# A change to a kernel

A Trainium2 kernel in Tile. Each change is traced through the code before it is run; then its result is given, and at the end why.

## The inputs

From the reference program:

~~~python
D_MODEL = 1024
BATCH = 1
SEQ = 1024
DEPTH = 2
CHUNK = 64
N_META = 16
N_MIXERS = 2
N_FOX = (DEPTH + 1) // 2
N_RWKV = DEPTH // 2
D_INNER = D_MODEL
FOX_HEAD_DIM = 64
FOX_HEADS = D_INNER // FOX_HEAD_DIM
Q_BLOCK = 128
FOX_IN = 4 * D_INNER + FOX_HEADS
RWKV_HEAD = 64
RWKV_HEADS = D_INNER // RWKV_HEAD
LORA_W = 64
LORA_A = 64
RWKV_IN = 4 * D_INNER + LORA_W + LORA_A
NORM_EPS = 1e-6
GN_EPS = 64e-5
DECAY_SCALE = math.exp(-0.5)
kernel_name = 'fox_rwkv7_meta_hybrid'
_drawn_inputs = setup_inputs
def setup_inputs(seed: int = 0) -> dict:
    key = jax.random.key(seed)
    ks = jax.random.split(key, 20)
    f32 = jnp.float32
    D = D_MODEL
    nrm = lambda kk, shape, s: jax.random.normal(kk, shape, f32) * s
    return {
        'x': nrm(ks[0], (BATCH, SEQ, D), 1.0),
        'meta_tokens': nrm(ks[1], (N_META, D), 1.0),
        'norm_pre': 1.0 + nrm(ks[2], (DEPTH, D), 0.02),
        'norm_post': 1.0 + nrm(ks[3], (DEPTH, D), 0.02),
        'fox_w_in': nrm(ks[4], (N_FOX, D, FOX_IN), D ** -0.5),
        'fox_b_f': jax.random.uniform(ks[5], (N_FOX, FOX_HEADS), f32, 1.0, 5.0),
        'fox_w_out': nrm(ks[6], (N_FOX, D_INNER, D), D_INNER ** -0.5),
        'rwkv_w_in': nrm(ks[7], (N_RWKV, D, RWKV_IN), D ** -0.5),
        'rwkv_mu': jax.random.uniform(ks[8], (N_RWKV, RWKV_IN), f32, 0.0, 1.0),
        'rwkv_w0': -0.5 + nrm(ks[9], (N_RWKV, D_INNER), 0.5),
        'rwkv_w_up': nrm(ks[10], (N_RWKV, LORA_W, D_INNER), 0.5 * LORA_W ** -0.5),
        'rwkv_a0': nrm(ks[11], (N_RWKV, D_INNER), 0.1),
        'rwkv_a_up': nrm(ks[12], (N_RWKV, LORA_A, D_INNER), 0.5 * LORA_A ** -0.5),
        'rwkv_k_k': 0.85 + nrm(ks[13], (N_RWKV, D_INNER), 0.05),
        'rwkv_k_a': 1.0 + nrm(ks[14], (N_RWKV, D_INNER), 0.05),
        'rwkv_r_k': nrm(ks[15], (N_RWKV, RWKV_HEADS, RWKV_HEAD), 0.1),
        'rwkv_ln_w': 1.0 + nrm(ks[16], (N_RWKV, D_INNER), 0.02),
        'rwkv_ln_b': nrm(ks[17], (N_RWKV, D_INNER), 0.02),
        'rwkv_w_out': nrm(ks[18], (N_RWKV, D_INNER, D), D_INNER ** -0.5),
    }
def setup_inputs(seed=0):
    import zlib
    import numpy as np
    out = dict(_drawn_inputs(seed))
    spreads = {}
    factors = {}
    for name, (base, spread) in spreads.items():
        noise = np.random.default_rng([zlib.crc32(name.encode()), seed]).standard_normal(out[name].shape)
        drawn = base * np.exp(spread * noise) if base else spread * noise
        out[name] = __import__('jax').numpy.asarray(drawn.astype(out[name].dtype))
    for name, factor in factors.items():
        out[name] = (out[name] * factor).astype(out[name].dtype)
    return out
~~~

## The kernel

This version passes the check below. Parts that the changes do not touch are left out, as marked.

~~~python
import math
from contextlib import ExitStack
import concourse.bass as bass
import concourse.tile as tile
from concourse import mybir
from concourse._compat import with_exitstack
from concourse.masks import make_identity
F32 = mybir.dt.float32
F32R = mybir.dt.float32r
AF = mybir.ActivationFunctionType
ALU = mybir.AluOpType
AX = mybir.AxisListType
PSUM = bass.MemoryType.PSUM
P = 128
D = 1024
KT = D // P
META = 16
SEQ = 1024
L = SEQ + META
NT = (L + P - 1) // P
LP = NT * P
NH = 16
HD = 64
NP = NH // 2
NORM_EPS = 1e-6
GN_EPS = 64e-5
DECAY = math.exp(-0.5)
NEG = -1.0e30
FCH = ((0, 384), (384, 384), (768, 272))
HV = ((0, 528, 48, ((0, 5), (5, 4))), (528, 512, 0, ((0, 4), (4, 4))))
MB = 5
MC = 9
LAG = 2
QCH = ((0, 256), (256, 256), (512, 256), (768, 272))
def drive(*streams):
    live = [[g, float(total), 0.0] for g, total in streams if g is not None]
    while live:
        live.sort(key=lambda s: s[2] / s[1])
        s = live[0]
        try:
            next(s[0])
            s[2] += 1
        except StopIteration:
            live.pop(0)
def seq(*gens):
    for g in gens:
        yield from g
def run(*gens):
    for _ in seq(*gens):
        pass
@with_exitstack
def fox_rwkv_kernel(
# ... lines 53 to 56 left out
    rwkv_k_a, rwkv_r_k, rwkv_ln_w, rwkv_ln_b, rwkv_w_out,
    out, dbg=None,
):
    nc = tc.nc
    pe, act, dve, pool, sp = nc.tensor, nc.scalar, nc.vector, nc.gpsimd, nc.sync
    dram = ctx.enter_context(tc.tile_pool(name="dram", bufs=1, space=bass.MemoryType.DRAM))
    h1_dram = dram.tile([L, D], F32, tag="h1", name="h1")
    zf_dram = dram.tile([NP, P, L], F32, tag="zf", name="zf")
    zr_dram = dram.tile([NP, P, SEQ], F32, tag="zr", name="zr")
    const = ctx.enter_context(tc.tile_pool(name="const", bufs=1, reuse_waits="tile"))
    ident = const.tile([P, P], F32, tag="ident", name="ident")
    make_identity(nc, ident)
    act.preload_act_table_set("natural_log_exp_and_others")
    eps_t = const.tile([P, 1], F32, tag="eps", name="eps")
    pool.memset(eps_t, NORM_EPS)
    ones = const.tile([P, P], F32, tag="ones", name="ones")
    pool.memset(ones, 1.0)
    zeros = const.tile([P, P], F32, tag="zeros", name="zeros")
    pool.memset(zeros, 0.0)
    wp = ctx.enter_context(tc.tile_pool(name="w", bufs=2, reuse_waits="tile"))
    def tok(i):
        return min(P, L - i * P)
    def rstd_of(pool_, ss, n, tag):
        r = pool_.tile([P, 1], F32, tag=tag, name=tag)
        act.activation(r[:n], ss[:n], AF.Ln, bias=eps_t[:n], scale=1.0 / D)
        act.activation(r[:n], r[:n], AF.Exp, scale=-0.5)
        return r
    def u_tile(tiles, banks, small, h, n, gB, parts):
        sq, un = tiles
        ss = small.tile([P, 1], F32, tag="ss", name="ss")
# ... lines 87 to 89 left out
        for half in range(2):
            pt = banks[half]()
            for j in range(4):
                k = half * 4 + j
                pe.transpose(pt[:, j, :n], un[:n, k * P : (k + 1) * P], ident[:n, :n])
            ks = slice(half * 4, half * 4 + 4)
            for a, b, dst in parts:
                hi, lo = dst(0, ks), dst(1, ks)
                act.activation(hi, pt[:, :, a:b], AF.Copy)
                dve.tensor_tensor(out=lo, in0=pt[:, :, a:b], in1=hi.bitcast(F32), op=ALU.subtract)
    def bcast_row(row_ap):
        return row_ap.partition_broadcast(P)
    def load_w(w_in, col, name):
        hi = wp.tile([P, KT, P], F32R, tag="whi", name="whi")
        lo = wp.tile([P, KT, P], F32R, tag="wlo", name="wlo")
        wv = w_in[0, :, col : col + P].rearrange("(k p) f -> p k f", p=P)
        for k0 in range(0, KT, 4):
            ks = slice(k0, k0 + 4)
            raw = wp.tile([P, 4, P], F32, tag="wraw", name="wraw")
            sp.dma_start(raw, wv[:, ks, :])
            act.activation(hi[:, ks, :], raw, AF.Copy)
            pool.tensor_tensor(out=lo[:, ks, :], in0=raw, in1=hi[:, ks, :].bitcast(F32), op=ALU.subtract)
        return hi, lo
    def proj_chunk(ps, w, u, cols, width):
        hi, lo = w
        n = 0
        for a, b in ((hi, u[0]), (hi, u[1]), (lo, u[0])):
            for k in range(KT):
                pe.matmul(ps[:, :width], a[:, k, :], b[:, k, cols : cols + width], start=n == 0, stop=n == 3 * KT - 1)
                n += 1
                if n % 6 == 0:
                    yield
    fx = ExitStack()
    fps = ctx.enter_context(ExitStack())
    pj = fps.enter_context(tc.tile_pool(name="fpj", bufs=2, space=PSUM, reuse_waits="tile"))
    pst = fps.enter_context(tc.tile_pool(name="fst", bufs=2, space=PSUM, reuse_waits="tile"))
    pmx = fps.enter_context(tc.tile_pool(name="fmx", bufs=1, space=PSUM, reuse_waits="tile"))
    pmisc = fps.enter_context(tc.tile_pool(name="fms", bufs=1, space=PSUM, reuse_waits="tile"))
    up = fx.enter_context(tc.tile_pool(name="u", bufs=1, reuse_waits="tile"))
    fset = fx.enter_context(tc.tile_pool(name="fset", bufs=1, reuse_waits="tile"))
    vp = fx.enter_context(tc.tile_pool(name="fv", bufs=3, reuse_waits="tile"))
    ep = fx.enter_context(tc.tile_pool(name="fe", bufs=LAG + 1, reuse_waits="tile"))
    sp2 = fx.enter_context(tc.tile_pool(name="fs", bufs=2, reuse_waits="tile"))
    uF = [up.tile([P, KT, L], F32R, tag=f"u{n}", name=f"u{n}") for n in ("hi", "lo")]
    NS = 4
    QX, QY, KX, KY = [None] * NS, [None] * NS, [None] * NS, [None] * NS
    def set_tile(nm, s, dt=F32R):
        return fset.tile([P, LP], dt, tag=f"{nm}{s}", name=f"{nm}{s}")
    rows2 = fset.tile([P, 1], F32, tag="rows2", name="rows2")
    pool.affine_select(out=rows2, in_=ones[:, 0:1], pattern=[[0, 1]], compare_op=ALU.is_ge, fill=0.0,
                       base=-66, channel_multiplier=1)
    cmask = fset.tile([P, P], F32, tag="cmask", name="cmask")
    pool.affine_select(out=cmask, in_=zeros, pattern=[[-1, P]], compare_op=ALU.is_ge, fill=NEG,
                       base=0, channel_multiplier=1)
    def head_set(s):
        QX[s], QY[s], KX[s], KY[s] = (set_tile(nm, s) for nm in ("qx", "qy", "kx", "ky"))
        act.activation(QX[s][64:68, :], ones[64:68, 0:1].to_broadcast([4, LP]), AF.Copy)
        dve.tensor_copy(KX[s][64:68, :], rows2[64:68, :].to_broadcast([4, LP]))
        dve.tensor_copy(QX[s][0:64, L:LP], zeros[0:64, : LP - L])
        dve.tensor_copy(KX[s][0:64, L:LP], zeros[0:64, : LP - L])
        dve.tensor_copy(KY[s][:, L:LP], zeros[:, : LP - L])
    gB = set_tile("ky", 3, F32)[:, :D]
    act.dma_start(gB, bcast_row(norm_pre[0]))
    for i in range(NT):
        n = tok(i)
        h = set_tile(("qx", "qy", "kx")[i % 3], 2, F32)[:, :D]
        if i == 0:
            sp.dma_start(h[:META], meta_tokens)
            sp.dma_start(h[META:P], x[0, 0 : P - META])
        else:
            sp.dma_start(h[:n], x[0, i * P - META : i * P - META + n])
        banks = (lambda: pst.tile([P, 4, P], F32, tag="st", name="tp"),
                 lambda: pmisc.tile([P, 4, P], F32, tag="pv", name="tp", bufs=2))
        tiles = (set_tile("ky", 2, F32)[:, :D], set_tile(("qx", "qy")[i % 2], 3, F32)[:, :D])
        u_tile(tiles, banks, sp2, h, n, gB, [(0, n, lambda q, ks, c=slice(i * P, i * P + n): uF[q][:, ks, c])])
    bf = fset.tile([NH, 1], F32, tag="bf", name="bf")
    act.dma_start(bf, fox_b_f[0].rearrange("(p o) -> p o", o=1))
    cb_dram = dram.tile([NH, 2, L], F32, tag="cb", name="cb")
    w = (wp.tile([P, KT, P], F32R, tag="whi", name="whi"), wp.tile([P, KT, P], F32R, tag="wlo", name="wlo"))
    wv = fox_w_in[0, :, 4 * D : 4 * D + NH].rearrange("(k p) f -> p k f", p=P)
    for k0 in range(0, KT, 4):
        ks = slice(k0, k0 + 4)
        raw = wp.tile([P, 4, P], F32, tag="wraw", name="wraw")
        pool.memset(raw, 0.0)
        sp.dma_start(raw[:, :, :NH], wv[:, ks, :])
        act.activation(w[0][:, ks, :], raw, AF.Copy)
        pool.tensor_tensor(out=w[1][:, ks, :], in0=raw, in1=w[0][:, ks, :].bitcast(F32), op=ALU.subtract)
    xb = vp.tile([P, NT, P], F32R, tag="vv", name="xb").rearrange("p a b -> p (a b)").bitcast(F32)[:NH, :L]
    for c0, cw in FCH:
        ps = pj.tile([P, 512], F32, tag="pj", name="pj")
        run(proj_chunk(ps, w, uF, c0, cw))
        dve.tensor_scalar(out=xb[:, c0 : c0 + cw], in0=ps[:NH, :cw], scalar1=bf, scalar2=None, op0=ALU.add)
    e = sp2.tile([P, L], F32, tag="zb", name="lf")[:NH, :]
    dve.scalar_tensor_tensor(out=e, in0=xb, scalar=-1.0, in1=xb, op0=ALU.mult, op1=ALU.min)
    act.activation(e, e, AF.Exp)
    act.activation(e, e, AF.Ln, bias=1.0)
    dve.tensor_scalar(out=xb, in0=xb, scalar1=0.0, scalar2=None, op0=ALU.min)
    dve.tensor_tensor(out=e, in0=e, in1=xb, op=ALU.subtract)
    one_r = sp2.tile([P, L], F32, tag="zb", name="one_r")[:NH, :]
    dve.memset(one_r, 1.0)
    dve.tensor_tensor_scan(out=xb, data0=one_r, data1=e, initial=0.0, op0=ALU.mult, op1=ALU.add)
    cbs = [vp.tile([P, NT, P], F32R, tag="vv", name="cb").rearrange("p a b -> p (a b)")[:NH, :L] for _ in range(2)]
    dve.tensor_copy(cbs[0], xb)
    dve.tensor_tensor(out=cbs[1], in0=xb, in1=cbs[0].bitcast(F32), op=ALU.subtract)
    for r in range(2):
        sp.dma_start(cb_dram[:, r, :], cbs[r].bitcast(F32))
    VV, ZB = {}, {}
    def proj_v(p):
        w = load_w(fox_w_in, 2 * D + p * P, "v")
        for hh in range(2):
            VV[2 * p + hh] = vp.tile([P, NT, P], F32R, tag="vv", name="vv")
        for c0, cw in FCH:
            ps = pj.tile([P, 512], F32, tag="pj", name="pj")
            yield from proj_chunk(ps, w, uF, c0, cw)
            vt = sp2.tile([P, 3 * P], F32, tag="vt", name="vt")
            if cw < 3 * P:
                pool.memset(vt[:, cw:], 0.0)
            act.activation(vt[:, :cw], ps[:, :cw], AF.Copy)
            pt = pj.tile([P, 4, P], F32, tag="pj", name="vtp")
            for j in range(3):
                pe.transpose(pt[:, j, :], vt[:, j * P : (j + 1) * P], ident)
            gs = slice(c0 // P, c0 // P + 3)
            for hh in range(2):
                vv = VV[2 * p + hh]
                src = pt[:, :3, hh * HD : (hh + 1) * HD]
                hi, lo = vv[:, gs, hh * HD : (hh + 1) * HD], vv[:, gs, HD - hh * HD : P - hh * HD]
                act.activation(hi, src, AF.Copy)
                dve.tensor_tensor(out=lo, in0=src, in1=hi.bitcast(F32), op=ALU.subtract)
    def proj_g(p):
        w = load_w(fox_w_in, 3 * D + p * P, "g")
        for c0, cw in FCH:
            ps = pj.tile([P, 512], F32, tag="pj", name="pj")
            yield from proj_chunk(ps, w, uF, c0, cw)
            s = sp2.tile([P, 3 * P], F32, tag="sg", name="sg")[:, :cw]
            act.activation(s, ps[:, :cw], AF.Exp, scale=-1.0)
            act.activation(s, s, AF.Ln, bias=1.0)
            act.activation(s, s, AF.Exp, scale=-1.0)
            dve.tensor_tensor(out=s, in0=ps[:, :cw], in1=s, op=ALU.mult)
            pool.tensor_tensor(out=s, in0=s, in1=ZB[p][:, c0 : c0 + cw], op=ALU.mult)
            sp.dma_start(zf_dram[p, :, c0 : c0 + cw], s)
    def proj_k(p):
        sets = [(2 * p + hh) % NS for hh in range(2)]
        w = load_w(fox_w_in, D + p * P, "k")
        for c0, cw in FCH:
            ps = pj.tile([P, 512], F32, tag="pj", name="pj")
            yield from proj_chunk(ps, w, uF, c0, cw)
            c = slice(c0, c0 + cw)
            for hh, s in enumerate(sets):
                src = ps[hh * HD : (hh + 1) * HD, :cw]
                act.activation(KX[s][0:64, c], src, AF.Copy)
                act.activation(KY[s][64:128, c], src, AF.Copy)
                dve.tensor_tensor(out=KY[s][0:64, c], in0=src, in1=KX[s][0:64, c].bitcast(F32), op=ALU.subtract)
        for hh, s in enumerate(sets):
            sp.dma_start(KX[s][64:66, :L].bitcast(F32), cb_dram[2 * p + hh])
    def proj_q(p):
        sets = [(2 * p + hh) % NS for hh in range(2)]
        w = load_w(fox_w_in, p * P, "q")
        for c0, cw in FCH:
            ps = pj.tile([P, 512], F32, tag="pj", name="pj")
            yield from proj_chunk(ps, w, uF, c0, cw)
            c = slice(c0, c0 + cw)
            for hh, s in enumerate(sets):
                src = ps[hh * HD : (hh + 1) * HD, :cw]
                act.activation(QX[s][0:64, c], src, AF.Copy, scale=0.125)
                act.activation(QY[s][0:64, c], src, AF.Copy, scale=0.125)
                dve.scalar_tensor_tensor(out=QY[s][64:128, c], in0=src, scalar=0.125,
                                         in1=QX[s][0:64, c].bitcast(F32), op0=ALU.mult, op1=ALU.subtract)
    def head_max(h):
        s = h % NS
        qx, kx = QX[s], KX[s]
        off = sp2.tile([P, 3, NT], F32, tag="off", name="off")
        mx = sp2.tile([P, NT], F32, tag="mx", name="mx")
        junk = sp2.tile([P, P], F32, tag="jk", name="jk")
        for qt in range(NT):
            wd = min(L, (qt + 1) * P)
            d0 = qt * P
            lhs = qx[0:66, d0 : d0 + P]
            for j, n0 in enumerate(range(0, wd, 512)):
                n1 = min(wd, n0 + 512)
                ps = pmx.tile([P, 512], F32, tag="mx", name="psmx")
                pe.matmul(ps[:, : n1 - n0], lhs, kx[0:66, n0:n1], start=True, stop=True)
                o1 = min(n1, d0) - n0
                if o1:
                    dve.tensor_reduce(out=off[:, j, qt : qt + 1], in_=ps[:, :o1], axis=AX.X, op=ALU.max)
                if n1 > d0:
                    dw = wd - d0
                    dve.tensor_tensor_reduce(out=junk[:, :dw], in0=ps[:, o1 : o1 + dw], in1=cmask[:, :dw], scale=1.0,
                                             scalar=off[:, j, qt : qt + 1] if o1 else -3.0e38,
                                             op0=ALU.add, op1=ALU.max, accum_out=mx[:, qt : qt + 1])
                yield
        dve.tensor_tensor(out=mx[:, 4:], in0=mx[:, 4:], in1=off[:, 0, 4:], op=ALU.max)
        dve.tensor_tensor(out=mx[:, 8:], in0=mx[:, 8:], in1=off[:, 1, 8:], op=ALU.max)
        pt = pmx.tile([P, 512], F32, tag="mx", name="pmt")
        pe.transpose(pt[:NT, :P], mx, ident)
        mr = sp2.tile([NT, 2, P], F32R, tag="mr", name="mr")
        act.activation(mr[:, 0, :], pt[:NT, :P], AF.Copy, scale=-1.0)
        dve.scalar_tensor_tensor(out=mr[:, 1, :], in0=pt[:NT, :P], scalar=-1.0, in1=mr[:, 0, :].bitcast(F32),
                                 op0=ALU.mult, op1=ALU.subtract)
        for r in range(2):
            sp.dma_start(qx[66 + r : 67 + r, :].bitcast(F32), mr[:, r, :].bitcast(F32))
    def head_main(h):
        s = h % NS
        p, hh = divmod(h, 2)
        qx, qy, kx, ky = QX[s], QY[s], KX[s], KY[s]
        if hh == 0:
            ZB[p] = sp2.tile([P, L], F32, tag="zb", name="zb")
        r0 = hh * HD
        rs = slice(r0, r0 + HD)
        os_ = slice(HD - r0, P - r0)
        def scores(c, kt):
            q0, qw = c["q0"], c["qw"]
            kn = min(P, L - kt * P)
            o = max(0, kt * P - q0)
            w = qw - o
            cs = slice(q0 + o, q0 + qw)
            ks = slice(kt * P, kt * P + P)
            ps = pst.tile([P, 512], F32, tag="st", name="st")
            pe.matmul(ps[:, :w], ky[:, ks], qy[:, cs], start=True, stop=False)
            pe.matmul(ps[:, :w], kx[0:68, ks], qx[0:68, cs], start=False, stop=True)
            if kt == 0:
                c["acc"] = sp2.tile([P, 272], F32, tag="acc", name="acc")
            acc = c["acc"]
            ex = ep.tile([P, 272], F32, tag="ex", name="ex") if kt else acc
            eh = ep.tile([P, 272], F32R, tag="eh", name="eh")
            el = ep.tile([P, 272], F32R, tag="el", name="el")
            act.activation(ex[:kn, :w], ps[:kn, :w], AF.Exp)
            if kt * P < q0:
                act.activation(eh[:kn, :w], ex[:kn, :w], AF.Copy)
            else:
                dw = min(P, w)
                pool.affine_select(out=ex[:kn, :dw], in_=ex[:kn, :dw], pattern=[[1, dw]],
                                   compare_op=ALU.is_ge, fill=0.0, base=0, channel_multiplier=-1)
                dve.tensor_copy(eh[:kn, :w], ex[:kn, :w])
            dve.tensor_tensor(out=el[:kn, :w], in0=ex[:kn, :w], in1=eh[:kn, :w].bitcast(F32), op=ALU.subtract)
            if kt:
                pool.tensor_tensor(out=acc[:kn, o:qw], in0=acc[:kn, o:qw], in1=ex[:kn, :w], op=ALU.add)
            return eh, el, kn, o, w
        def values(c, kt, eh, el, kn, o, w):
            q0, qw, nk = c["q0"], c["qw"], c["nk"]
            if kt == 0:
                c["po"] = pmisc.tile([P, 512], F32, tag="pv", name="pv", bufs=2)
            po = c["po"]
            for n, e in enumerate((eh, el)):
                pe.matmul(po[:, o:qw], VV[h][:kn, kt, :], e[:kn, :w],
                          start=kt == 0 and n == 0, stop=kt == nk - 1 and n == 1)
        def finish(c):
            q0, qw, po = c["q0"], c["qw"], c["po"]
            pl = pmisc.tile([P, 512], F32, tag="ms", name="ms")
            pe.matmul(pl[:, :qw], ones, c["acc"][:, :qw], start=True, stop=True)
            rl = sp2.tile([P, 272], F32, tag="rl", name="rl")
            act.activation(rl[rs, :qw], pl[rs, :qw], AF.Ln)
            act.activation(rl[rs, :qw], rl[rs, :qw], AF.Exp, scale=-1.0)
            ol = sp2.tile([P, 272], F32, tag="ol", name="ol")
            act.activation(ol[rs, :qw], po[os_, :qw], AF.Copy)
            dve.tensor_tensor(out=ol[rs, :qw], in0=po[rs, :qw], in1=ol[rs, :qw], op=ALU.add)
            dve.tensor_tensor(out=ZB[p][rs, q0 : q0 + qw], in0=ol[rs, :qw], in1=rl[rs, :qw], op=ALU.mult)
        late = []
        for q0, qw in QCH:
            c = dict(q0=q0, qw=qw, nk=min(NT, (q0 + qw + P - 1) // P))
            for kt in range(c["nk"]):
                r = scores(c, kt)
                late.append(lambda c=c, kt=kt, r=r: values(c, kt, *r))
                if kt == c["nk"] - 1:
                    late[-1] = lambda c=c, kt=kt, r=r: (values(c, kt, *r), finish(c))
                if len(late) > LAG:
                    late.pop(0)()
                yield
        for f in late:
            f()
# ... lines 359 to 361 left out
    MAIN, MAX, PROJ = 21, 14, 12
    drive((head_max(0), MAX), (proj_v(0), PROJ))
    head_set(2)
    head_set(3)
    for p in range(NP):
        last = p == NP - 1
        a = (seq(proj_k(p + 1), proj_q(p + 1)), 2 * PROJ) if not last else (proj_g(p - 1), PROJ)
        drive((head_main(2 * p), MAIN), (head_max(2 * p + 1), MAX), a)
        if last:
            drive((head_main(2 * p + 1), MAIN), (proj_g(p), PROJ))
        else:
            b = (seq(proj_v(p + 1), proj_g(p - 1)), 2 * PROJ) if p else (proj_v(p + 1), PROJ)
            drive((head_main(2 * p + 1), MAIN), (head_max(2 * p + 2), MAX), b)
    fx.close()
    upool = ctx.enter_context(tc.tile_pool(name="ur", bufs=1, side="right", reuse_waits="tile"))
    UW = HV[0][1] + 2
    uR = [upool.tile([P, KT, UW], F32R, tag=f"r{n}", name=f"r{n}") for n in ("hi", "lo")]
    T1 = HV[1][0] - 1
    u2_dram = dram.tile([2, P, KT, L - T1], F32, tag="u2", name="u2")
    for t in uR:
        dve.tensor_copy(t[:, :, 0:1], zeros[:, :KT].rearrange("p (k o) -> p k o", o=1))
    def load_wo(wo, raw_of, src):
        whi = wo.tile([P, KT, D], F32R, tag="whi", name="wohi")
        wlo = wo.tile([P, KT, D], F32R, tag="wlo", name="wolo")
        for k in range(KT):
            raw = raw_of()
            sp.dma_start(raw, src[k * P : (k + 1) * P, :])
            act.activation(whi[:, k, :], raw, AF.Copy)
            dve.tensor_tensor(out=wlo[:, k, :], in0=raw, in1=whi[:, k, :].bitcast(F32), op=ALU.subtract)
        return whi, wlo
    def out_proj(halves, zhi, zlo, whi, wlo):
        for half, ps in enumerate(halves):
            cs = slice(half * 512, half * 512 + 512)
            m = 0
            for a, b in ((zhi, whi), (zhi, wlo), (zlo, whi)):
                for k in range(KT):
                    pe.matmul(ps, a[:, k, :], b[:, k, cs], start=m == 0, stop=m == 3 * KT - 1)
                    m += 1
    def post_norm(small, halves, jk, h, n, gpost):
        ss = small.tile([P, 2], F32, tag="ss2", name="ss2")
        for half, ps in enumerate(halves):
            act.activation(jk[:n, :512], ps[:n], AF.Square, accum_out=ss[:n, half : half + 1])
        dve.tensor_tensor(out=ss[:n, 0:1], in0=ss[:n, 0:1], in1=ss[:n, 1:2], op=ALU.add)
        r = rstd_of(small, ss[:, 0:1], n, "rstd2")
        for half, ps in enumerate(halves):
            cs = slice(half * 512, half * 512 + 512)
            dve.scalar_tensor_tensor(out=jk[:n, cs], in0=ps[:n], scalar=r[:n], in1=gpost[:n, cs], op0=ALU.mult, op1=ALU.mult)
        pool.tensor_tensor(out=h[:n], in0=h[:n], in1=jk[:n], op=ALU.add)
    with ExitStack() as fo:
        wo = fo.enter_context(tc.tile_pool(name="wo", bufs=1, reuse_waits="tile"))
        t2 = fo.enter_context(tc.tile_pool(name="t2", bufs=2, reuse_waits="tile"))
        whi, wlo = load_wo(wo, lambda: t2.tile([P, D], F32, tag="wor", name="wor"), fox_w_out[0])
        gpost = wo.tile([P, D], F32, tag="gpost", name="gpost")
        act.dma_start(gpost, bcast_row(norm_post[0]))
        gpre = wo.tile([P, D], F32, tag="gpre", name="gpre")
        act.dma_start(gpre, bcast_row(norm_pre[1]))
        for i in range(NT):
            n = tok(i)
            z = t2.tile([P, KT, P], F32, tag="z2", name="z2")
            if n < P:
                pool.memset(z, 0.0)
            sp.dma_start(z[:, :, :n], zf_dram[:, :, i * P : i * P + n].rearrange("k p t -> p k t"))
            h = t2.tile([P, D], F32, tag="h2", name="h2")
            if i == 0:
                sp.dma_start(h[:META], meta_tokens)
                sp.dma_start(h[META:P], x[0, 0 : P - META])
            else:
                sp.dma_start(h[:n], x[0, i * P - META : i * P - META + n])
            zhi = t2.tile([P, KT, P], F32R, tag="zhi", name="zhi")
            zlo = t2.tile([P, KT, P], F32R, tag="zlo", name="zlo")
            act.activation(zhi, z, AF.Copy)
            dve.tensor_tensor(out=zlo, in0=z, in1=zhi.bitcast(F32), op=ALU.subtract)
            if i % 2:
                halves = [pmisc.tile([P, 512], F32, tag="pv", name="pm", bufs=2) for _ in range(2)]
            else:
                halves = [pj.tile([P, 512], F32, tag="pj", name="pm") for _ in range(2)]
            out_proj(halves, zhi, zlo, whi, wlo)
            jk = t2.tile([P, D], F32, tag="junk", name="junk")
            post_norm(t2, halves, jk, h, n, gpost)
            sp.dma_start(h1_dram[i * P : i * P + n, :], h[:n])
            t0, t1 = i * P, i * P + n
            parts = []
            if t0 <= HV[0][1]:
                e = min(t1, HV[0][1] + 1)
                parts.append((0, e - t0, lambda q, ks, c=slice(t0 + 1, e + 1): uR[q][:, ks, c]))
            if t1 > T1:
                f = max(t0, T1)
                us = [t2.tile([P, KT, P], F32R, tag=f"us{q}", name=f"us{q}") for q in range(2)]
                parts.append((f - t0, n, lambda q, ks, us=us, w=t1 - f: us[q][:, ks, :w]))
            banks = [lambda: pst.tile([P, 4, P], F32, tag="st", name="tp")] * 2
            u_tile((jk, t2.tile([P, D], F32, tag="un", name="un")), banks, t2, h, n, gpre, parts)
            if t1 > T1:
                for q in range(2):
                    sp.dma_start(u2_dram[q, :, :, f - T1 : t1 - T1], us[q][:, :, : t1 - f].bitcast(F32))
    fps.close()
    drp = ctx.enter_context(tc.tile_pool(name="drp", bufs=2, space=bass.MemoryType.DRAM))
    with ExitStack() as rx:
        rc = rx.enter_context(tc.tile_pool(name="rc", bufs=1, reuse_waits="tile"))
        r1 = rx.enter_context(tc.tile_pool(name="r1", bufs=1, reuse_waits="tile"))
        r2 = rx.enter_context(tc.tile_pool(name="r2", bufs=2, reuse_waits="tile"))
        rb = rx.enter_context(tc.tile_pool(name="rb", bufs=6, reuse_waits="tile"))
        rr = rx.enter_context(tc.tile_pool(name="rr", bufs=3, reuse_waits="tile"))
        pj = rx.enter_context(tc.tile_pool(name="rpj", bufs=2, space=PSUM, reuse_waits="tile"))
        psc = rx.enter_context(tc.tile_pool(name="rsc", bufs=1, space=PSUM, reuse_waits="tile"))
        pch = rx.enter_context(tc.tile_pool(name="rch", bufs=1, space=PSUM, reuse_waits="tile"))
        A, B = slice(0, 64), slice(64, 128)
        hsl = (A, B)
        vrow = r1.tile([P, 256], F32, tag="pr", name="vrow")[:, :P]
        off = {}
        n = 0
        for nm, t, cnt in (("mu", rwkv_mu, 33), ("w0", rwkv_w0, 8), ("a0", rwkv_a0, 8), ("kk", rwkv_k_k, 8),
                           ("ka", rwkv_k_a, 8), ("rk", rwkv_r_k, 8), ("lw", rwkv_ln_w, 8), ("lb", rwkv_ln_b, 8)):
            src = t[0] if nm != "rk" else t[0].rearrange("h d -> (h d)")
            act.dma_start(vrow[n : n + cnt, :], src.rearrange("(t p) -> t p", p=P))
            off[nm] = n
            n += cnt
        pv = psc.tile([P, 512], F32, tag="sc0", name="sc0")
        pe.transpose(pv[:, :n], vrow[:n, :], ident[:n, :n])
        vec = rc.tile([P, n], F32, tag="vec", name="vec")
        dve.tensor_copy(vec, pv[:, :n])
        omu = rc.tile([P, 33], F32, tag="omu", name="omu")
        dve.tensor_scalar(out=vec[:, 24:32], in0=vec[:, 24:32], scalar1=0.5, scalar2=None, op0=ALU.mult)
        dve.tensor_scalar(out=omu, in0=vec[:, 0:33], scalar1=-1.0, scalar2=1.0, op0=ALU.mult, op1=ALU.add)
        dve.tensor_scalar(out=omu[:, 24:32], in0=vec[:, 24:32], scalar1=-1.0, scalar2=0.5, op0=ALU.mult, op1=ALU.add)
        for nm in ("w0", "a0", "ka"):
            o = off[nm]
            dve.tensor_scalar(out=vec[:, o : o + 8], in0=vec[:, o : o + 8], scalar1=0.5, scalar2=None, op0=ALU.mult)
        oka = rc.tile([P, 8], F32, tag="oka", name="oka")
        dve.tensor_scalar(out=oka, in0=vec[:, off["ka"] : off["ka"] + 8], scalar1=-1.0, scalar2=1.0, op0=ALU.mult, op1=ALU.add)
        def col(nm, p):
            return vec[:, off[nm] + p : off[nm] + p + 1]
        m_le = rc.tile([P, HD], F32, tag="mle", name="mle")
        m_lt = rc.tile([P, HD], F32, tag="mlt", name="mlt")
        bsum = rc.tile([P, P], F32, tag="bsum", name="bsum")
        cent = rc.tile([P, P], F32, tag="cent", name="cent")
        pool.memset(bsum, 0.0)
        for hs in hsl:
            pool.memset(bsum[hs, hs], 1.0)
            for m, bs in ((m_le, 0), (m_lt, -1)):
                pool.affine_select(out=m[hs], in_=ones[hs, :HD], pattern=[[1, HD]], compare_op=ALU.is_ge, fill=0.0,
                                   base=bs, channel_multiplier=-1)
        dve.scalar_tensor_tensor(out=cent, in0=bsum, scalar=-1.0 / HD, in1=ident, op0=ALU.mult, op1=ALU.add)
        bs2 = rc.tile([P, 2], F32, tag="bs2", name="bs2")
        dve.tensor_copy(bs2[:, 0:1], bsum[:, 0:1])
        dve.tensor_copy(bs2[:, 1:2], bsum[:, HD : HD + 1])
        nhalf = rc.tile([P, 8], F32, tag="nhalf", name="nhalf")
        pool.memset(nhalf, -0.5)
        rst = rc.tile([P, MB, HD], F32, tag="rst", name="rst")
        pool.memset(rst, 1.0)
        pool.memset(rst[:, :, 0:1], 0.0)
        ML = MC * HD
        TW = rc.tile([P, ML], F32R, tag="TW", name="TW")
        TA = rc.tile([P, ML], F32R, tag="TA", name="TA")
        rS = rc.tile([P, 2, ML], F32, tag="rS", name="rS")
        vSs = [rc.tile([P, 2, ML], F32, tag=f"vS{n}", name=f"vS{n}") for n in range(2)]
        Es = [rc.tile([P, 2, ML], F32, tag=f"E{n}", name=f"E{n}") for n in range(2)]
        G = rc.tile([P, 2, ML], F32, tag="G", name="G")
        LTs = [rc.tile([P, 4 * MC, HD], F32, tag=f"LT{n}", name=f"LT{n}") for n in range(2)]
        for t in LTs:
            pool.memset(t[32:64, :, 0:32], 0.0)
        Sst = rc.tile([P, NP, HD], F32, tag="Sst", name="Sst")
        pool.memset(Sst, 0.0)
        def span(v, b):
            t0, n, pad, blocks = HV[v]
            c0, m = blocks[b]
            lo = pad if b == 0 else 0
            return c0 * HD, m * HD, lo, c0 * HD + lo - pad
        def mix(v, b, ps, j, dst):
            _, bw, lo, _ = span(v, b)
            nt = bw - lo
            tmp = r2.tile([P, MB * HD], F32, tag="mt", name="mt")
            act.activation(tmp[:, :nt], ps[:, 0:nt], AF.Identity, scale=vec[:, j : j + 1])
            dve.scalar_tensor_tensor(out=dst, in0=ps[:, 1 : nt + 1], scalar=omu[:, j : j + 1], in1=tmp[:, :nt],
                                     op0=ALU.mult, op1=ALU.add)
        def r_proj(v, b, w):
            _, bw, lo, u0 = span(v, b)
            ps = pj.tile([P, 512], F32, tag="pj", name="pj")
            run(proj_chunk(ps, w, uR, u0, bw - lo + 2))
            return ps
        def r_lora(v):
# ... lines 542 to 545 left out
            for b in range(2):
# ... lines 547 to 549 left out
                lw = r2.tile([P, MB * HD], F32, tag="ks", name="ks")
                mix(v, b, ps, 32, lw[:, :nt])
                th = r2.tile([P, MB * HD], F32, tag="tw", name="tw")
                act.activation(th[0:64, :nt], lw[0:64, :nt], AF.Tanh)
                cs = slice(c0 + lo, c0 + bw)
                act.activation(TW[0:64, cs], th[0:64, :nt], AF.Copy)
                dve.tensor_tensor(out=TW[64:128, cs], in0=th[0:64, :nt], in1=TW[0:64, cs].bitcast(F32), op=ALU.subtract)
                act.activation(TA[64:128, cs], lw[64:128, :nt], AF.Copy)
                dve.tensor_tensor(out=TA[0:64, cs], in0=lw[64:128, :nt], in1=TA[64:128, cs].bitcast(F32), op=ALU.subtract)
        def r_stage1(s):
# ... lines 560 to 562 left out
            s["gam"] = r2.tile([P, 2, MC], F32, tag="gam", name="gam")
            s["ssd"] = drp.tile([4, MC * HD], F32, tag="ssd", name="ssd")
            pad = HV[v][2]
            for i in range(2):
# ... lines 567 to 576 left out
                for nm, t in (("wu", rwkv_w_up), ("au", rwkv_a_up)):
                    raw = r1.tile([P, P], F32, tag="luraw", name="luraw")
                    for hs in hsl:
                        sp.dma_start(raw[hs, :], t[0, :, p * P : (p + 1) * P])
                    hi = r1.tile([P, P], F32R, tag=nm + "h", name=nm + "h")
                    lo_ = r1.tile([P, P], F32R, tag=nm + "l", name=nm + "l")
# ... lines 583 to 591 left out
        def r_kblock(s, i, p, b, ps, lws):
# ... lines 593 to 597 left out
            F = lambda t: t.rearrange("p c t -> p (c t)")[:, :bw]
            kS = r2.tile([P, MB, HD], F32, tag="ks", name="ks")
# ... lines 600 to 603 left out
            for nm, (hi, lo_), T, half in (("tw", lws[0], TW, A), ("ta", lws[1], TA, B)):
                ps = psc.tile([P, 512], F32, tag="sc0" if half is A else "sc1", name="sc0")
                pe.matmul(ps[:, :bw], hi, T[:, cs], start=True, stop=False)
                pe.matmul(ps[:, :bw], lo_[half], T[half, cs], start=False, stop=True)
                t = r2.tile([P, MB, HD], F32, tag=nm, name=nm)
# ... lines 609 to 612 left out
            gi = r1.tile([P, MB, HD], F32, tag="gi", name="gi")
            dve.tensor_tensor_scan(out=F(gi), data0=F(rst), data1=F(thw), initial=0.0, op0=ALU.mult, op1=ALU.add)
            g65 = r1.tile([P, MB, HD + 1], F32, tag="g65", name="g65")
# ... lines 616 to 619 left out
            kk = r1.tile([P, MB, HD], F32, tag="kk", name="kk")
            dve.tensor_scalar(out=F(kk), in0=F(kS), scalar1=col("kk", p), scalar2=None, op0=ALU.mult)
            act.activation(F(thw), F(kk), AF.Square)
            ps = psc.tile([P, 512], F32, tag="sc0", name="sc0")
            pe.matmul(ps[:2, :bw], bs2, F(thw), start=True, stop=True)
            ssr = r1.tile([2, MB * HD], F32, tag="ssr", name="ssr")
            act.activation(ssr[:, :bw], ps[:2, :bw], AF.Copy)
            act.dma_start(s["ssd"][2 * i : 2 * i + 2, cs], ssr[:, :bw])
            AR = rb.tile([P, MB, 3, HD], F32, tag="AR", name="AR")
            PQ = rb.tile([P, MB, 2, HD], F32, tag="PQ", name="PQ")
            BK = rb.tile([P, MB, 2, HD], F32, tag="BK", name="BK")
# ... lines 631 to 636 left out
            kf = r1.tile([P, MB, HD], F32, tag="kf", name="kf")
# ... lines 638 to 644 left out
            ps = psc.tile([P, 512], F32, tag="sc1", name="sc1")
            pe.matmul(ps[:, :bw], bsum, rS[:, i, cs], start=True, stop=True)
            E = s["E"][:, i, cs]
            dve.tensor_tensor(out=E, in0=ps[:, :bw], in1=s["vS"][:, i, cs], op=ALU.mult)
            pool.tensor_scalar(out=E, in0=E, scalar1=col("lb", p), scalar2=None, op0=ALU.add)
            for j0 in range(0, nck, 4):
                m = min(4, nck - j0)
                js = slice(j0, j0 + m)
                pss = [psc.tile([P, 4, 2, HD], F32, tag=f"sc{hh}", name=f"sc{hh}") for hh in range(2)]
# ... lines 654 to 664 left out
        def r_invert(s):
            nu = 4 * s["nck"]
            NU = 2 * nu
            LT = s["LT"]
            ltd = drp.tile([64, 4 * MC, HD], F32, tag="ltd", name="ltd")
            act.dma_start(ltd[:, :nu, :], LT[64:128, :nu, :])
            lu = r1.tile([P, 4 * MC, 32], F32, tag="lu", name="lu")[:NU, :32, :]
            g = r1.tile([P, 32], F32, tag="g", name="g")[:NU]
# ... lines 673 to 682 left out
            tu = r1.tile([P, 32, 32], F32, tag="tu", name="tu")[:NU]
            pr = r1.tile([P, 256], F32, tag="pr", name="pr")[:NU]
# ... lines 685 to 694 left out
            ttd = drp.tile([8 * MC, 32, 32], F32, tag="ttd", name="ttd")
# ... lines 696 to 700 left out
            tg = r1.tile([P, 4 * MC, 32], F32, tag="lu", name="tg")
# ... lines 702 to 704 left out
            for u0 in range(0, nu, 16):
                m = min(16, nu - u0)
                ps = pch.tile([P, 16, 32], F32, tag=f"ch{n % 2}", name=f"mg{n % 2}")
# ... lines 708 to 711 left out
            for u0 in range(0, nu, 16):
                m = min(16, nu - u0)
                ps = pch.tile([P, 16, 32], F32, tag=f"ch{n % 2}", name=f"mg{n % 2}")
# ... lines 715 to 718 left out
        def r_stage2(s):
            v, q = s["v"], s["q"]
            for i in range(2):
                p = 2 * q + i
                w = load_w(rwkv_w_in, 3 * D + p * P, "g")
                for b in range(2):
# ... lines 725 to 728 left out
                    th = r2.tile([P, MB * HD], F32, tag="mt", name="mt")
# ... lines 730 to 732 left out
        def r_prep(s, i, c):
            m = min(2, s["nck"] - c)
            t = rr.tile([P, 2, 4, HD], F32, tag="rhs", name="rhs")
            w3 = rr.tile([P, 2, 2, HD], F32, tag="w3", name="w3")
            pv = pch.tile([P, 8, HD], F32, tag="vt", name="vt")
# ... lines 738 to 747 left out
        def r_scan(s):
# ... lines 749 to 757 left out
            for c in range(nck):
                e = c % 2
                lastc = c == nck - 1
                if not (v == 0 and c == 0) and y0 is None:
                    y0 = c
                    Y = pch.tile([P, 2, 4, HD], F32, tag="Y", name="Y")
                for i in range(2):
# ... lines 765 to 767 left out
                    S = (t[A, 3, :], t[B, 2, :])
                    ps = pch.tile([P, 8, HD], F32, tag=f"ch{i}", name=f"ch{i}")
                    zs = r1.tile([64, 2, HD], F32, tag=f"zs{i}", name=f"zs{i}")
# ... lines 771 to 778 left out
                    if not (lastc and v == 1):
                        sg = r1.tile([P, HD], F32, tag=f"Sg{i}", name=f"Sg{i}")
# ... lines 781 to 801 left out
        def r_fin(s, c0, Y):
            y = r2.tile([P, 2, 4, HD], F32, tag="y", name="y")
            act.activation(y, Y, AF.Copy)
            var = r2.tile([P, 8], F32, tag="va", name="va")
            yv = y.rearrange("p i c d -> p (i c) d")
            z = [r1.tile([P, 4, HD], F32, tag=f"z{i}", name=f"z{i}") for i in range(2)]
# ... lines 808 to 816 left out
            for i in range(2):
                p = 2 * s["q"] + i
                pt = pch.tile([P, 4, 2, HD], F32, tag="vt", name="vt")
# ... lines 820 to 846 left out
    with ExitStack() as ro:
        wo = ro.enter_context(tc.tile_pool(name="rwo", bufs=1, reuse_waits="tile"))
        wr = ro.enter_context(tc.tile_pool(name="rwr", bufs=2, reuse_waits="tile"))
        t2 = ro.enter_context(tc.tile_pool(name="rt2", bufs=2, reuse_waits="tile"))
        pm = ro.enter_context(tc.tile_pool(name="rpm", bufs=2, space=PSUM, reuse_waits="tile"))
        act.preload_act_table_set("natural_log_exp_and_others")
        whi = wo.tile([P, KT, D], F32R, tag="whi", name="wohi")
        wlo = wo.tile([P, KT, D], F32R, tag="wlo", name="wolo")
        for k in range(KT):
            raw = wr.tile([P, D], F32, tag="wor", name="wor")
# ... lines 857 to 859 left out
        gpost = wo.tile([P, D], F32, tag="gpost", name="gpost")
        act.dma_start(gpost, bcast_row(norm_post[1]))
        for i in range(SEQ // P):
            z = t2.tile([P, KT, P], F32, tag="z2", name="z2")
            sp.dma_start(z, zr_dram[:, :, i * P : (i + 1) * P].rearrange("k p t -> p k t"))
            h = t2.tile([P, D], F32, tag="h2", name="h2")
            sp.dma_start(h, h1_dram[META + i * P : META + (i + 1) * P, :])
            zhi = t2.tile([P, KT, P], F32R, tag="zhi", name="zhi")
            zlo = t2.tile([P, KT, P], F32R, tag="zlo", name="zlo")
            act.activation(zhi, z, AF.Copy)
            dve.tensor_tensor(out=zlo, in0=z, in1=zhi.bitcast(F32), op=ALU.subtract)
            ps = pm.tile([P, D], F32, tag="pm", name="pm")
# ... lines 872 to 878 left out
            jk = t2.tile([P, D], F32, tag="junk", name="junk")
            ss = t2.tile([P, 1], F32, tag="ss", name="ss")
# ... lines 881 to 885 left out
_INS = ['x', 'meta_tokens', 'norm_pre', 'norm_post', 'fox_w_in', 'fox_b_f', 'fox_w_out', 'rwkv_w_in', 'rwkv_mu',
        'rwkv_w0', 'rwkv_w_up', 'rwkv_a0', 'rwkv_a_up', 'rwkv_k_k', 'rwkv_k_a', 'rwkv_r_k', 'rwkv_ln_w',
        'rwkv_ln_b', 'rwkv_w_out']
_OUTS = [((1, 1024, 1024), 'float32')]
def kernel(**inputs):
# ... lines 891 to 897 left out
    for name in _INS:
        a = _np.ascontiguousarray(inputs[name])
        arrays[f"in_{name}_dram"] = a
        args.append(nc.dram_tensor(f"in_{name}_dram", a.shape, _mybir.dt.from_np(a.dtype), kind="ExternalInput").ap())
    for i, (shape, dtype) in enumerate(_OUTS):
        dt = _mybir.dt.from_np(_np.dtype(dtype))
        args.append(nc.dram_tensor(f"out_{i}_dram", shape, dt, kind="ExternalOutput").ap())
# ... lines 905 to 910 left out
~~~

## The check

Each version is built for the chip and then run in the instruction-level simulator with its race detector on. The run must end, and the outputs must be finite and agree with the reference within bounds. A version can fail by a data race, a semaphore race, a deadlock, NaN or inf, wrong values, a read of memory that it has not written, or a refusal by the build. The simulator fills memory that was never written with NaN and refuses most reads of bytes that still belong to an earlier tile. Tile gives a tile its slot at its first write; tiles of one tag take their slots in the order in which the code first writes them, while other ready work may be reordered; a deadlock over slots is found when the kernel is built. The race detector takes semaphore waits and drains, with what follows from them, as order. Queue order serves between TensorE's matmuls and transposes, except in the row-tile case below; on another engine it does not order a compute instruction's write after an earlier compute instruction's read, whatever the distance. It also counts as data races, when nothing orders them, two engines on one PSUM bank and 32-partition quadrant, reads included; two matmuls from different row tiles of one tiling mode into one bank and quadrant; and two Pool instructions in which different Q7 cores both read or both write the same 16 partitions, the cores being counted from each operand's start partition. A wait on an engine's compute instruction covers its earlier compute instructions. Most reads of SBUF or PSUM bytes last written under another tensor's name are refused, padding included.

## Change 1, to the kernel above

~~~diff
--- before.py
+++ after.py
@@ -198,35 +198,48 @@
         w = load_w(fox_w_in, 2 * D + p * P, "v")
         for hh in range(2):
             VV[2 * p + hh] = vp.tile([P, NT, P], F32R, tag="vv", name="vv")
+        pend = []
         for c0, cw in FCH:
             ps = pj.tile([P, 512], F32, tag="pj", name="pj")
-            yield from proj_chunk(ps, w, uF, c0, cw)
+            for n, _ in enumerate(proj_chunk(ps, w, uF, c0, cw)):
+                if n == 6 // 6 and pend:
+                    pend.pop(0)()
+                yield
             vt = sp2.tile([P, 3 * P], F32, tag="vt", name="vt")
             if cw < 3 * P:
                 pool.memset(vt[:, cw:], 0.0)
             act.activation(vt[:, :cw], ps[:, :cw], AF.Copy)
-            pt = pj.tile([P, 4, P], F32, tag="pj", name="vtp")
-            for j in range(3):
-                pe.transpose(pt[:, j, :], vt[:, j * P : (j + 1) * P], ident)
-            gs = slice(c0 // P, c0 // P + 3)
-            for hh in range(2):
-                vv = VV[2 * p + hh]
-                src = pt[:, :3, hh * HD : (hh + 1) * HD]
-                hi, lo = vv[:, gs, hh * HD : (hh + 1) * HD], vv[:, gs, HD - hh * HD : P - hh * HD]
-                act.activation(hi, src, AF.Copy)
-                dve.tensor_tensor(out=lo, in0=src, in1=hi.bitcast(F32), op=ALU.subtract)
-    def proj_g(p):
+            def turn(vt=vt, c0=c0):
+                pt = pj.tile([P, 4, P], F32, tag="pj", name="vtp")
+                for j in range(3):
+                    pe.transpose(pt[:, j, :], vt[:, j * P : (j + 1) * P], ident)
+                gs = slice(c0 // P, c0 // P + 3)
+                for hh in range(2):
+                    vv = VV[2 * p + hh]
+                    src = pt[:, :3, hh * HD : (hh + 1) * HD]
+                    hi, lo = vv[:, gs, hh * HD : (hh + 1) * HD], vv[:, gs, HD - hh * HD : P - hh * HD]
+                    act.activation(hi, src, AF.Copy)
+                    dve.tensor_tensor(out=lo, in0=src, in1=hi.bitcast(F32), op=ALU.subtract)
+            pend.append(turn)
+        yield
+        pend.pop(0)()
+    def proj_g(p, late=None):
         w = load_w(fox_w_in, 3 * D + p * P, "g")
         for c0, cw in FCH:
             ps = pj.tile([P, 512], F32, tag="pj", name="pj")
             yield from proj_chunk(ps, w, uF, c0, cw)
-            s = sp2.tile([P, 3 * P], F32, tag="sg", name="sg")[:, :cw]
+            s = sp2.tile([P, 3 * P], F32, tag="sg", name="sg", bufs=3)[:, :cw]
             act.activation(s, ps[:, :cw], AF.Exp, scale=-1.0)
             act.activation(s, s, AF.Ln, bias=1.0)
             act.activation(s, s, AF.Exp, scale=-1.0)
             dve.tensor_tensor(out=s, in0=ps[:, :cw], in1=s, op=ALU.mult)
-            pool.tensor_tensor(out=s, in0=s, in1=ZB[p][:, c0 : c0 + cw], op=ALU.mult)
-            sp.dma_start(zf_dram[p, :, c0 : c0 + cw], s)
+            def apply(s=s, c0=c0, cw=cw):
+                pool.tensor_tensor(out=s, in0=s, in1=ZB[p][:, c0 : c0 + cw], op=ALU.mult)
+                sp.dma_start(zf_dram[p, :, c0 : c0 + cw], s)
+            if late is None:
+                apply()
+            else:
+                late.append(apply)
     def proj_k(p):
         sets = [(2 * p + hh) % NS for hh in range(2)]
         w = load_w(fox_w_in, D + p * P, "k")
@@ -259,7 +272,7 @@
         qx, kx = QX[s], KX[s]
         off = sp2.tile([P, 3, NT], F32, tag="off", name="off")
         mx = sp2.tile([P, NT], F32, tag="mx", name="mx")
-        junk = sp2.tile([P, P], F32, tag="jk", name="jk")
+        junk = sp2.tile([P, P], F32, tag="jk", name="jk", bufs=1)
         for qt in range(NT):
             wd = min(L, (qt + 1) * P)
             d0 = qt * P
@@ -279,9 +292,10 @@
                 yield
         dve.tensor_tensor(out=mx[:, 4:], in0=mx[:, 4:], in1=off[:, 0, 4:], op=ALU.max)
         dve.tensor_tensor(out=mx[:, 8:], in0=mx[:, 8:], in1=off[:, 1, 8:], op=ALU.max)
+        yield
         pt = pmx.tile([P, 512], F32, tag="mx", name="pmt")
         pe.transpose(pt[:NT, :P], mx, ident)
-        mr = sp2.tile([NT, 2, P], F32R, tag="mr", name="mr")
+        mr = sp2.tile([NT, 2, P], F32R, tag="mr", name="mr", bufs=1)
         act.activation(mr[:, 0, :], pt[:NT, :P], AF.Copy, scale=-1.0)
         dve.scalar_tensor_tensor(out=mr[:, 1, :], in0=pt[:NT, :P], scalar=-1.0, in1=mr[:, 0, :].bitcast(F32),
                                  op0=ALU.mult, op1=ALU.subtract)
@@ -336,30 +350,37 @@
             q0, qw, po = c["q0"], c["qw"], c["po"]
             pl = pmisc.tile([P, 512], F32, tag="ms", name="ms")
             pe.matmul(pl[:, :qw], ones, c["acc"][:, :qw], start=True, stop=True)
-            rl = sp2.tile([P, 272], F32, tag="rl", name="rl")
+            rl = sp2.tile([P, 272], F32, tag="rl", name="rl", bufs=1)
             act.activation(rl[rs, :qw], pl[rs, :qw], AF.Ln)
             act.activation(rl[rs, :qw], rl[rs, :qw], AF.Exp, scale=-1.0)
-            ol = sp2.tile([P, 272], F32, tag="ol", name="ol")
+            ol = sp2.tile([P, 272], F32, tag="ol", name="ol", bufs=1)
             act.activation(ol[rs, :qw], po[os_, :qw], AF.Copy)
             dve.tensor_tensor(out=ol[rs, :qw], in0=po[rs, :qw], in1=ol[rs, :qw], op=ALU.add)
             dve.tensor_tensor(out=ZB[p][rs, q0 : q0 + qw], in0=ol[rs, :qw], in1=rl[rs, :qw], op=ALU.mult)
-        late = []
+        late, ends, done = [], [], []
+        def advance():
+            if ends and len(done) >= ends[0][0]:
+                finish(ends.pop(0)[1])
+            if late:
+                late.pop(0)()
+            done.append(0)
         for q0, qw in QCH:
             c = dict(q0=q0, qw=qw, nk=min(NT, (q0 + qw + P - 1) // P))
             for kt in range(c["nk"]):
                 r = scores(c, kt)
                 late.append(lambda c=c, kt=kt, r=r: values(c, kt, *r))
                 if kt == c["nk"] - 1:
-                    late[-1] = lambda c=c, kt=kt, r=r: (values(c, kt, *r), finish(c))
+                    ends.append((len(done) + len(late) + 1, c))
                 if len(late) > LAG:
-                    late.pop(0)()
+                    advance()
                 yield
-        for f in late:
-            f()
+        while late or ends:
+            advance()
+            yield
     head_set(0)
     head_set(1)
     run(proj_k(0), proj_q(0))
-    MAIN, MAX, PROJ = 21, 14, 12
+    MAIN, MAX, PROJ = 21 + LAG, 15, 72 // 6
     drive((head_max(0), MAX), (proj_v(0), PROJ))
     head_set(2)
     head_set(3)
@@ -368,7 +389,10 @@
         a = (seq(proj_k(p + 1), proj_q(p + 1)), 2 * PROJ) if not last else (proj_g(p - 1), PROJ)
         drive((head_main(2 * p), MAIN), (head_max(2 * p + 1), MAX), a)
         if last:
-            drive((head_main(2 * p + 1), MAIN), (proj_g(p), PROJ))
+            late = []
+            drive((head_main(2 * p + 1), MAIN), (proj_g(p, late), PROJ))
+            for f in late:
+                f()
         else:
             b = (seq(proj_v(p + 1), proj_g(p - 1)), 2 * PROJ) if p else (proj_v(p + 1), PROJ)
             drive((head_main(2 * p + 1), MAIN), (head_max(2 * p + 2), MAX), b)
~~~

### Trace

1. The diff, in order.
 - `proj_v`: the transpose and split of each chunk become `turn`, queued in `pend` and run inside the next chunk's matmuls or after a last `yield`. It touches PSUM tag `pj` (2 slots), `vt` (2) and `vv` (3).
 - `proj_g`: `sg` goes to 3 slots, and the multiply by `ZB[p]` and the store become `apply`, optionally deferred.
 - `head_max`: `jk` and `mr` go to 1 slot, and a `yield` comes before the transpose.
 - `finish`: `rl` and `ol` go to 1 slot.
 - `head_main`: `finish` is separated from the last `values` through `ends`, `done` and `advance`. It touches `acc`, `pv` and `ms`.
 - Drive weights change, and the last `proj_g` defers its applies until after the drive.

2. `proj_v` trips. `proj_chunk` issues 24 matmuls and yields at n = 6, 12, 18, 24, so `enumerate` gives 0 to 3, and `n == 6 // 6` is the second yield. Three chunks give 12 yields, which matches `72 // 6`.
 - Chunk 0: `pend` is empty, and turn0 is appended.
 - Chunk 1: turn0 runs after 12 matmuls, and turn1 is appended.
 - Chunk 2: turn1 runs, and turn2 is appended.
 - After the loop there is one more yield, then turn2. No entry is left over or popped from an empty list.
 - `vt=vt, c0=c0` bind at definition; `p` is the generator's own argument. The values are right.

3. Can tag `pj` deadlock? First writes come in the order ps0, ps1, pt0, ps2, pt1, pt2 on two slots.
 - pt0 needs ps0 released, and its only reader is `act.activation(vt[:, :cw], ps[:, :cw], AF.Copy)`, which depends on nothing later.
 - ps2 needs ps1 or pt0 released: ps1 by the vt1 copy, pt0 by its splits.
 - pt1 is written while ps2 is half accumulated and takes the other slot, needing both earlier tiles released. All their readers are traced before it.
 - vt2 reuses vt0's slot, and vt0's readers, the transposes of turn0, are already traced.
 - No tile waits on a later one, so this closes.

4. Do the transposes in the middle of a matmul group disturb it? The pt and ps tiles are in separate one-bank slots. The Trainium skill's PSUM page says that `first_mm` clears bits only over the bank containing the output, so ps keeps its partial sum. The open group survives.

5. `vv` slots. `proj_v(p + 1)` runs beside `head_main(2 * p + 1)`, which reads VV[2p+1]. The two new tiles need the free slot and that of VV[2p]. `head_main(2 * p)` ended in the previous drive, all its `values` having been traced by its flush loop. For p = 0 the slots belonged to `xb` and the `cbs`, whose readers precede. The third turn covers groups 6 to 8, and `pool.memset(vt[:, cw:], 0.0)` writes columns 272 to 383 first, so nothing unwritten is transposed.

6. `head_main` counts. nk is 2, 4, 6, 9, in total 21, with LAG 2, so advances begin at step 3, one per step.
 - Chunk 0 ends at step 2: done 0, late 2, threshold 3. Its last `values` is advance 2; `finish` comes at the start of advance 4 (step 6).
 - Chunk 1 ends at step 6: done 3, late 3, threshold 7. Its last `values` is advance 6; `finish` is in advance 8.
 - Chunk 2 ends at step 12: done 9, late 3, threshold 13; `finish` is in advance 14.
 - Chunk 3 ends at step 21: done 18, late 3, threshold 22. Step 21 makes done 19. The flush pops values 20 and 21, then makes an empty advance (done 22), then calls `finish`. Both lists are empty and the loop ends.
 - Each `finish` therefore follows the `stop=True` matmul of its own `po`.

7. Do the live tiles fit?
 - `acc` has 2 slots. acc of chunk 2 is first written at step 7; acc of chunk 0 has its last read in `finish` at step 6. This is the tightest place, and the read is traced one step before the write that needs the slot. Chunk 3's acc comes at step 13, after finish(1) at step 10.
 - `pv` has 2 slots. po1 starts at advance 3 while po0 lives, and po0 is finished in advance 4. po2 starts at advance 7 in po0's slot, while po1 waits for advance 8. po3 starts at advance 13, after po1 is gone.
 - `eh` and `el` have 3 slots. At step i the score tile needs slot i-3, whose `values` ran at step i-1, as the advance cadence is unchanged.
 - Across heads, the flush completes before the next drive starts. It holds.

8. `rl`, `ol`, `jk`, `mr` with one slot. Each new tile waits for the last access of the former one: the `ZB` multiply, the `in1=ol[rs, :qw]` add and following read, the same DVE reduce, and the two row DMAs of `mr`. These accesses are traced before the next first write and depend on nothing after it. `rl[rs]` and `ol[rs]` are written in the same `finish` before being read, so a different `rs` in the next head exposes no old bytes. The cost is waiting, not a cycle.

9. The `yield` in `head_max`. Only one `head_max` is live in any drive, `mx` and `off` have two slots, and `pmt` still follows every reader of `psmx` in the one `mx` bank. Per head there are 4 + 8 + 3 = 15 yields, now 16; `MAX = 15` is only a weight in `drive`, which stops on `StopIteration`. Likewise `MAIN` 23 against 25 yields. The rows qx[66:68] are still traced before the drive whose `head_main` reads them.

10. `ZB` reads. Non-last calls use `proj_g(p - 1)`, whose heads both drained in an earlier drive, so the immediate `apply()` sees all of ZB[p-1]. ZB[p+1] takes its `zb` slot in a later drive than that read.
 - In the last drive `finish` now comes later than before, so would `proj_g(p)` read ZB columns too early? `late.append(apply)` followed by `for f in late: f()` after the drive places every read after the final `finish`.
 - Three `s` tiles stay live and `sg` has exactly three slots; the previous three were released by their stores.
 - `s`, `c0` and `cw` are bound per chunk. The stores precede `fx.close()` and the later `zf_dram` loads in trace order, so Tile sees those dependencies.

11. Space and operands. Per partition `sg` adds 1536 B; `jk` gives back 512, `mr` 1024, `rl` 1088 and `ol` 1088, so the pool shrinks. No PSUM tag gains a slot: 2 + 2 + 1 + 2 + 1 = 8 banks. GpSimd in `apply` has SBUF operands only, satisfying the Trainium skill's rule that it cannot touch PSUM. The omitted part of `u_tile` is unseen; its call and printed tags are unaltered.

12. Weighing. No fault was followed to a failure. The riskiest access is the deferred `c["acc"]` and `po` read in `finish`, closed by the count that puts it at step 6, before step 7 reuses the `acc` slot. Next is the last `proj_g`'s read of `ZB[p]`, closed by `for f in late`. The forecast is a pass.

Verdict before the run: it passes the check (chance of passing: 90 in 100).

### Result

The version passed the check.

## Why change 1 passed

A near version read memory that it had not written, or went out of bounds:

~~~text
RuntimeError: Attempt to read data for sbuf tensor zb_8831 (id: 1325) accessed memory that's potentially conflicting with
  - zb_6525 (line 304, id: 975)
~~~

From that version to this one (the hunks that bear on the fault; 4 others are left out):

~~~diff
--- before.py
+++ after.py
@@ -224,16 +224,21 @@
         yield
         pend.pop(0)()
-    def proj_g(p):
+    def proj_g(p, late=None):
         w = load_w(fox_w_in, 3 * D + p * P, "g")
         for c0, cw in FCH:
             ps = pj.tile([P, 512], F32, tag="pj", name="pj")
             yield from proj_chunk(ps, w, uF, c0, cw)
-            s = sp2.tile([P, 3 * P], F32, tag="sg", name="sg")[:, :cw]
+            s = sp2.tile([P, 3 * P], F32, tag="sg", name="sg", bufs=3)[:, :cw]
             act.activation(s, ps[:, :cw], AF.Exp, scale=-1.0)
             act.activation(s, s, AF.Ln, bias=1.0)
             act.activation(s, s, AF.Exp, scale=-1.0)
             dve.tensor_tensor(out=s, in0=ps[:, :cw], in1=s, op=ALU.mult)
-            pool.tensor_tensor(out=s, in0=s, in1=ZB[p][:, c0 : c0 + cw], op=ALU.mult)
-            sp.dma_start(zf_dram[p, :, c0 : c0 + cw], s)
+            def apply(s=s, c0=c0, cw=cw):
+                pool.tensor_tensor(out=s, in0=s, in1=ZB[p][:, c0 : c0 + cw], op=ALU.mult)
+                sp.dma_start(zf_dram[p, :, c0 : c0 + cw], s)
+            if late is None:
+                apply()
+            else:
+                late.append(apply)
     def proj_k(p):
         sets = [(2 * p + hh) % NS for hh in range(2)]
@@ -385,5 +390,8 @@
         drive((head_main(2 * p), MAIN), (head_max(2 * p + 1), MAX), a)
         if last:
-            drive((head_main(2 * p + 1), MAIN), (proj_g(p), PROJ))
+            late = []
+            drive((head_main(2 * p + 1), MAIN), (proj_g(p, late), PROJ))
+            for f in late:
+                f()
         else:
             b = (seq(proj_v(p + 1), proj_g(p - 1)), 2 * PROJ) if p else (proj_v(p + 1), PROJ)
~~~

The weakest place is the last drive, the only one where `proj_g(p)` runs beside the `head_main` that fills `ZB[p]`. In head 15, `finish` for columns 256 to 511 now comes at step 10 and the last one in the 25th `next`, while `MAIN` is 23.

By hand, from `drive`: `proj_g` reaches its first multiply at progress 4/12, after eight `head_main` steps (8/23). Undeferred, that multiply reads columns 0 to 383, so rows 64 to 127 of columns 256 to 383 are unwritten. Its third multiply, at 12/12, also precedes the 25th `next`.

The near version has the multiply undeferred, and its message names one `zb` tile read over bytes of an older one. `zb` has two slots, so these are likely `ZB[7]` and `ZB[5]`; the message gives no columns. The rule, from the message and the check's text, is that most reads of SBUF or PSUM bytes last written under another tensor's name are refused.

Here `late.append(apply)` and `for f in late` put the reads after the whole drive; `bufs=3` on `sg` holds the three waiting chunks.

Before change 1, `finish` ran with the last `values`, at step 8; the tie 7/21 against 4/12 let that step go first. A chip would likely use `ZB[5]`'s stale values in the near version: not run.

The trace in hindsight. The forecast was right. Step 10 decided it: it asked whether `proj_g(p)` reads ZB columns too early and closed this with `for f in late: f()`, also counting three live `s` tiles against three `sg` slots. Step 6's counts (advances 4, 8, 14, and `finish` after done 22) recount correctly, as do steps 7, 9 and 11.



Step 12 ranked the `acc` read first and the ZB read second; the near run shows the ZB read is the one that fails without its line. Step 10 did not run `drive` by hand to show that the early read would really occur. The pass settles the slot doubts of steps 3, 7 and 8 for the simulator. Step 11 noted unseen lines of `u_tile`, untouched.

To carry over. When a producer's last write is delayed in an interleaved drive, run the drive's progress by hand and check that every consumer in the same drive is traced after that write, since a former order may rest on a tie of weights.
